# A change to a kernel

A Trainium2 kernel in raw Bass. Each change is traced through the code before it is run; then its result is given, and at the end why.

## The inputs

From the reference program:

~~~python
D_MODEL = 1024
BATCH = 1
SEQ = 1024
DEPTH = 2
DEC_BATCH = 8
DEC_SEQ = 8
PAST_LEN = 1024
PAGE_SIZE = 128
RWKV_HEADS = 12
RWKV_HS = 64
W_RWKV = RWKV_HEADS * RWKV_HS
LORA_W = 64
LORA_A = 64
LORA_V = 32
LNX_EPS = 64e-5
SHIFT_FIRST = 3 * W_RWKV + LORA_W + LORA_A
SHIFT_REST = SHIFT_FIRST + LORA_V
DIFF_HEADS = 6
DIFF_HD = 64
W_DIFF = DIFF_HEADS * 2 * DIFF_HD
MEM_TOKENS = 256
MEM_HEADS = 4
MEM_HD = 64
W_MEM = MEM_HEADS * MEM_HD
MIX = W_RWKV + W_MEM
ROPE_THETA = 10000.0
Q_BLOCK = 128
NORM_EPS = 1e-6
NEG_INF = -1e30
kernel_name = "yoco_rwkv7_diffattn_mem_decoder_step"
~~~

The reference program's inputs, by name, type and shape:

~~~text
x_prompt: float32 [1, 1024, 1024]
x_sample: float32 [8, 8, 1024]
mem_prompt: float32 [1, 256, 1024]
state_wkv: float32 [1, 8, 12, 64, 64]
state_shift: float32 [1, 8, 1024]
cache_k: float32 [80, 128, 6, 2, 64]
cache_v: float32 [80, 128, 6, 128]
cache_mem_k: float32 [2, 8, 256, 4, 64]
cache_mem_v: float32 [2, 8, 256, 4, 64]
page_table: int32 [8, 8]
norm_g: float32 [2, 1024]
a_w_in_first: float32 [1024, 3712]
a_mu_first: float32 [2432]
a_w_in_rest: float32 [0, 1024, 3744]
a_mu_rest: float32 [0, 2464]
a_w0: float32 [1, 768]
a_w_up: float32 [1, 64, 768]
a_a0: float32 [1, 768]
a_a_up: float32 [1, 64, 768]
a_v0: float32 [0, 768]
a_v_up: float32 [0, 32, 768]
a_k_k: float32 [1, 768]
a_k_a: float32 [1, 768]
a_r_k: float32 [1, 768]
a_lnx_g: float32 [1, 768]
a_lnx_b: float32 [1, 768]
kv_norm_g: float32 [1024]
kv_w: float32 [1024, 1536]
kv_k_g: float32 [64]
b_w_in: float32 [1, 1024, 2048]
b_q_g: float32 [1, 64]
b_lam: float32 [1, 4, 64]
b_subln_g: float32 [1, 128]
mem_norm_g: float32 [2, 1024]
mem_w_kv: float32 [2, 1024, 512]
mem_k_g: float32 [2, 64]
mem_q_g: float32 [2, 64]
w_out: float32 [2, 1024, 1024]
~~~

## The kernel

This version passes the check below. Parts that the changes do not touch are left out, as marked.

~~~python
import math
from contextlib import ExitStack
import numpy as np
import concourse.bass as bass
from concourse import mybir
F32 = mybir.dt.float32
I32 = mybir.dt.int32
ALU = mybir.AluOpType
ACT = mybir.ActivationFunctionType
X = mybir.AxisListType.X
P = 128
D = 1024
KC = D // P
SEQ = 1024
NT = SEQ // P
B = 8
TS = 8
NS = B * TS
TT = SEQ + NS
TX = TT + B
NTILE = NT + 1
# ... lines 22 to 25 left out
DH = 6
# ... lines 27 to 33 left out
LEAD = 220
# ... lines 35 to 39 left out
    parts, at = {}, 0
# ... lines 41 to 115 left out
class Stage:
# ... lines 117 to 134 left out
    def sems(self, names):
        return [self.sem(x) for x in names.split()]
# ... lines 137 to 158 left out
    at, w = _VEC[name]
    return vecs[:, at:at + w] if i is None else vecs[:, at + i:at + i + 1]
def row(rows, name, a=0, b=None):
    at, w = _ROW[name]
    return rows[:, at + a:at + (w if b is None else b)]
def const_view(const, name):
    part, at, w = _AT[name]
# ... lines 166 to 172 left out
def front(nc, i, mem, base, vecs, eps, masks, rows, x_sb, xT, wide, bank, omu, lora, up, rw_w, mkT, mv, spare, spare2, out_k, out_v, shifts):
    FIRST = 5
    GROUPED = [range(0, FIRST), range(FIRST, NTILE)]
    with Stage(nc, "front") as st:
# ... lines 177 to 192 left out
        prev = spare[:, :, :].rearrange("p k t -> p (k t)")[:, 0:SEQ + 1]
# ... lines 194 to 299 left out
        def _(act):
# ... lines 301 to 352 left out
            for j, (a, b) in enumerate(COLS):
                ps, mu = wide[:, LEAD + a:LEAD + b], vec(vecs, "mu", 18)
# ... lines 355 to 376 left out
        def _(dve):
# ... lines 378 to 433 left out
            for j, (a, b) in enumerate(COLS):
                dve.wait_ge(scaled, j + 1)
                ps, omu_ = wide[:, LEAD + a:LEAD + b], omu[:, 18:19]
                e = min(b, SEQ)
                ins = nc.vector.scalar_tensor_tensor(out=lora[:, a:e], in0=ps[:, 0:e - a], scalar=omu_, in1=prev[:, a:e], op0=ALU.mult,
                                                     op1=ALU.add)
                if j == 2:
                    ins = nc.vector.scalar_tensor_tensor(out=lora[:, SEQ:TT].rearrange("p (b t) -> p b t", b=B),
                                                         in0=ps[:, SEQ - a:TT - a].rearrange("p (b t) -> p b t", b=B), scalar=omu_,
                                                         in1=prev_s[:, :, 0:TS], op0=ALU.mult, op1=ALU.add)
                ins.then_inc(mixed, 1)
CH = 64
NCHUNK = TT // CH
NPC = NCHUNK - 1
GROUPS = NPC // 4
# ... lines 449 to 455 stand in the diff
FILL = [range(s * len(PARTS) // SLOTS, (s + 1) * len(PARTS) // SLOTS) for s in range(SLOTS)]
NPIECE = len(PIECES)
TAIL = [(kind, c, j) for kind in "QSE" for c in range(2) for j in range(len(COL3))]
# ... lines 459 to 469 left out
def ended(step):
    return ended_in(step, FILL, PARTS, lambda i: DEPTH_OF.get(PIECES[i][0], 1) - 1)
def tail_ended(step):
    return ended_in(step, TFILL, TPARTS, lambda i: 0 if TAIL[i][0] == "S" else KC - 1)
def rwkv_pairs(nc, w_in, state_d, new_state_p, new_state_s, const, vecs, rows, omu, xT, wide, bank, lora, up, w, mq, y_m, y_last, y_d, lent, lent_d):
# ... lines 475 to 480 left out
    with Stage(nc, "rwkv") as st:
        prev_s = st.sb("prev_s", [P, B, TS + 1])
        kT, rT, vT, aT = mq[:, 0, :], mq[:, 1, :], y_m[:, 0, :], y_m[:, 1, :]
        beT, kaT = [st.sb(n, [P, TT]) for n in ("beT", "kaT")]
        sig = st.sb("sig", [P, TT])
        dinv = st.sb("dinv", [P, TT])
        dec = st.sb("dec", [P, NPC, CH + 1])
        dec_s = st.sb("dec_s", [P, B, TS + 1])
        gT = [st.sb("gT", [P, TT]), y_last]
# ... lines 490 to 514 left out
        kkT = dd[:, :, :].rearrange("p n t -> p (n t)")
        prev = mm_[:, :, :].rearrange("p n t -> p (n t)")
# ... lines 517 to 520 left out
        lent_out, lent_back, sums_ready, factors_ready, first_ready, copied, joined = st.sems(
            "lent_out lent_back sums_ready factors_ready first_ready copied joined")
        (s0_loaded, hv_ready, piece_done, prev_ready, mix_read, th_read, h_read, g_tanh, gate_read, sq_ready, sig_ready,
         cum_ready, dec_ready, rn_ln, rn_ready, prep_ready, filled, tok_turned, tok_ready, bonus_mm, bonus_ready, values_mm, ov_ready, am_mm, am_ready,
# ... lines 525 to 527 left out
         y_turned, y_gated, y_stored, tail_mm, tail_q, tail_sq, tail_ln, tail_rn, tail_tanh, tail_gate, dve_chain, act_chain, pool_chain) = st.sems(
            "s0_loaded hv_ready piece_done prev_ready mix_read th_read h_read g_tanh gate_read sq_ready sig_ready "
            "cum_ready dec_ready rn_ln rn_ready prep_ready filled tok_turned tok_ready bonus_mm bonus_ready values_mm ov_ready am_mm am_ready "
# ... lines 531 to 542 left out
        W_CHUNK = {"K": 6, "R": 0, "V": 12, "G": 21}
        KH = KC // 2
        CW = COL3[0][1]
        U2, U3 = u_own[:, 0], u_own[:, 1]
        F2, F3 = f_own[:, 0], f_own[:, 1]
        U4 = [t[:, 0:2 * CW].rearrange("p (k c) -> p k c", k=2) for t in lent]
        F4 = [t[:, 2 * CW:2 * CW + 2 * P].rearrange("p (k c) -> p k c", k=2) for t in lent]
        X12 = xT[:, 0:KH, CW:2 * CW]
# ... lines 551 to 560 stand in the diff
        def psum_piece(i):
            if PIECES[i][0] in "XY":
                return 0, CW, wide[:, (4 + i % 4) * 512:(4 + i % 4) * 512 + CW]
            a, b = COL3[int(PIECES[i][1])]
            if PIECES[i][0] in "WAH":
# ... lines 566 to 571 left out
        def chunks(t):
            return t[:, 0:SEQ].rearrange("p (n t) -> p n t", t=CH)
        def samples(t):
            return t[:, SEQ:TT].rearrange("p (b t) -> p b t", t=TS)
        def group(g):
            return slice(4 * g, 4 * g + 4) if g < GROUPS else slice(NPC, NCHUNK)
        def level_bank(g):
            return bank[:, (4, 5, 6, 2)[g], 0:4 * CH].rearrange("p (u t) -> p u t", t=CH) if g < GROUPS else bank[:, 7, 0:CH].unsqueeze(1)
# ... lines 580 to 590 left out
        def _(sp):
            for d, t in zip(lent_d, lent):
                sp.dma_start(d, t).then_inc(lent_out, 16)
            sp.dma_start(lent_d[2].rearrange("p (k c) -> p k c", k=KH), X12).then_inc(lent_out, 16)
            for q in range(PAIRS):
# ... lines 596 to 602 stand in the diff
                sp.dma_start(s0[:, :, :], state_d[:, 2 * q:2 * q + 2, :, :].rearrange("b h i j -> (h i) b j")).then_inc(s0_loaded, 16)
            for i, c in enumerate((19, 20, 27, 28)):
                if i < 2:
                    sp.wait_ge(piece_done, piece(PAIRS - 1, ("Y6", "G2")[i]))
# ... lines 607 to 616 left out
        def _(pool):
# ... lines 618 to 631 left out
            def store_y(p):
                pool.wait_ge(y_gated, 3 * (p + 1))
                pool.dma_start(y_d[:, p, :], gT[p % 2][:, :]).then_inc(y_stored, 16)
            one = const_view(const, "id2").unsqueeze(1)
            link(nc.gpsimd.memset(stat[:, 2, :], -0.5))
            link(nc.gpsimd.memset(am[:, :, :, :], 0.0))
            nc.gpsimd.tensor_copy(am[:, :, 0, :], bcast(one, [P, NCHUNK, CH])).then_inc(filled, 1)
            nc.gpsimd.tensor_copy(first[:, :, :], bcast(one, [P, NCHUNK, CH])).then_inc(filled, 1)
# ... lines 640 to 650 left out
        def _(pe):
            def turned(out, src, d):
                return pe.matmul(out, src, ident[d, d], start=True, stop=True)
# ... lines 654 to 660 stand in the diff
                    pe.wait_ge(joined, 14 * q + 7 * "XY".index(kind) + READ_BY[j])
                elif kind in "WA":
                    pe.wait_ge(th_read, 6 * q + 2 * j + "WA".index(kind) + 1)
                elif kind == "H":
# ... lines 665 to 667 left out
            def projection_part(q, x):
                i, k = PARTS[x]
                kind = PIECES[i][0]
# ... lines 671 to 673 left out
                if kind in JOBS:
                    load = JOBS.index(kind)
# ... lines 676 to 678 left out
                    if k == KC - 1:
                        mm.then_inc(piece_done, 1)
                elif kind in "XY":
                    n, j = 2 * q + "XY".index(kind), int(PIECES[i][1])
                    if k == 0 and j == 0 and kind == "Y":
# ... lines 684 to 691 left out
                    if k == KH - 1:
                        mm.then_inc(piece_done, 1)
                elif kind == "H":
                    pe.wait_ge(sq_ready, q + 1)
                    pe.matmul(out, headsum, kkT[:, a:b], start=True, stop=True).then_inc(piece_done, 1)
                else:
                    d = half["WA".index(kind)]
                    pe.matmul(out, up[d, q * P:(q + 1) * P], lora[d, a:b], start=True, stop=True).then_inc(piece_done, 1)
# ... lines 700 to 789 left out
            def middle(p):
                pe.wait_ge(mix_read, 6 * (p + 1))
# ... lines 792 to 804 left out
                pe.wait_ge(prep_ready, p + 1)
# ... lines 806 to 959 left out
        def _(act):
            link = Chain(act, act_chain)
            act.wait_ge(hv_ready, 1)
            def scaled(q, i):
                kind = PIECES[i][0]
# ... lines 965 to 983 stand in the diff
                a, b, ps = psum_piece(i)
                act.wait_ge(piece_done, NPIECE * q + i + 1)
                nc.scalar.activation(out[:, a:min(b, TT)], ps[:, 0:min(b, TT) - a], ACT.Tanh, scale=0.5, bias=bias).then_inc(done, 1)
            def tail_read(i):
                kind, c, j = TAIL[i]
                a, b, ps = tail_piece(i)
# ... lines 990 to 994 left out
                if kind == "S":
                    nc.scalar.activation(q_sq[c][:, a:b], ps, ACT.Ln, scale=1.0 / HS, bias=eps_tile(nc)[:, 0:1]).then_inc(tail_ln, 1)
                else:
                    nc.scalar.activation(y_m[:, c, a:b], ps, ACT.Tanh, scale=0.5).then_inc(tail_tanh, 1)
            def feed(q, n):
                if q == PAIRS:
                    if TAIL.index(("S", 1, 2)) in tail_ended(n - 1):
# ... lines 1002 to 1007 left out
                for i in ended(n):
                    kind = PIECES[i][0]
                    if kind in "KRV":
                        scaled(q, i)
                    elif kind == "W":
                        tanh(q, i, sig, hv[:, 0, q:q + 1], th_read)
                    elif kind == "A":
                        tanh(q, i, aT, hv[:, 1, q:q + 1], th_read)
                    elif kind == "G":
# ... lines 1017 to 1035 stand in the diff
                    nc.scalar.activation(dinv[:, :], cum[:, :], ACT.Exp, scale=W_GATE).then_inc(dec_ready, 1)
                if n == 11:
                    act.wait_ge(h_read, 3 * (q + 1))
                    nc.scalar.activation(rnT[:, :], rnT[:, :], ACT.Ln).then_inc(rn_ln, 1)
# ... lines 1040 to 1044 left out
            for p in range(PAIRS):
# ... lines 1046 to 1052 left out
                nc.scalar.copy(v_tok[:, NPC, :], bank[:, 7, CH:2 * CH])
                nc.scalar.copy(tok[:, :, NPC, :], bank[:, 7, 2 * CH:4 * CH].rearrange("p (c i) -> p c i", c=2)).then_inc(tok_ready, 1)
# ... lines 1055 to 1097 left out
        def _(dve):
# ... lines 1099 to 1101 left out
            nc.vector.memset(dec[:, :, 0:1], 1.0)
# ... lines 1103 to 1106 left out
            nc.vector.tensor_scalar(hv[:, 1, :], vec(vecs, "a0"), 0.5, None, ALU.mult).then_inc(hv_ready, 1)
            dve.wait_ge(hv_ready, 1)
            def mixed(q, i):
                kind = PIECES[i][0]
# ... lines 1111 to 1119 stand in the diff
            def mixed_sums(q, kind, out, n):
                s = omu[:, W_CHUNK[kind] + q:W_CHUNK[kind] + q + 1]
                if kind == "K":
                    dve.wait_ge(gate_read, 2 * q)
# ... lines 1124 to 1134 stand in the diff
                dve.wait_ge(piece_done, NPIECE * q + i + 1)
                dve.wait_ge(copied, 2 * q + 1 + "XY".index(kind))
                for out, src, after in (((c12, c11, 0),), ((c22, c12, 1),), ((c11, c11, 1),), ((c21, c22, 2),), ((c22, c22, 4), (c12, c12, 4)),
                                        ((c12, c12, 6),))[j - 1]:
                    if after:
# ... lines 1140 to 1146 stand in the diff
                        dve.wait_ge(w_loaded[side], 16 * n)
                    dve.wait_ge(piece_done, piece(q, "X6") if kind == "Y" else piece(q - 1, "Y6"))
                else:
                    dve.wait_ge(lent_out, 48)
                link(nc.vector.tensor_tensor(F3, one[:, 0:KH, :], two[:, 0:KH, :], ALU.subtract))
                link(nc.vector.tensor_tensor(F2, two[:, KH:KC, :], F3, ALU.subtract))
                for part in range(2):
                    k = slice(2 * part, 2 * part + 2)
# ... lines 1155 to 1162 stand in the diff
                x11, x21, x22 = xT[:, 0:KH, 0:CW], xT[:, KH:KC, 0:CW], xT[:, KH:KC, CW:2 * CW]
                link(nc.vector.tensor_tensor(U3, x22, X12, ALU.subtract))
                link(nc.vector.tensor_tensor(U2, U3, x11, ALU.add))
                dve.wait_ge(lent_out, 48)
# ... lines 1167 to 1172 left out
            def tail_read(i):
                kind, c, j = TAIL[i]
                a, b, ps = tail_piece(i)
                if kind == "Q":
                    dve.wait_ge(tail_mm, i + 1)
                    nc.vector.tensor_copy(mq[:, c, a:b], ps).then_inc(tail_q, 1)
                elif kind == "E":
# ... lines 1180 to 1185 left out
                    nc.vector.scalar_tensor_tensor(out=y_m[:, c, a:b], in0=y_m[:, c, a:b], scalar=1.0, in1=ps,
                                                   op0=ALU.add, op1=ALU.mult).then_inc(tail_gate, 1)
            def feed(q, n):
                if q == PAIRS:
                    for i in tail_ended(n):
                        tail_read(i)
                    return
                ar = arT[:, :]
# ... lines 1194 to 1216 stand in the diff
                    elif kind == "H":
                        dve.wait_ge(piece_done, NPIECE * q + i + 1)
                        nc.vector.tensor_scalar(rnT[:, a:b], ps, 1e-24, None, ALU.max).then_inc(h_read, 1)
                    elif kind == "G":
                        e = min(b, TT)
                        dve.wait_ge(g_tanh, 2 * q + 2)
                        nc.vector.scalar_tensor_tensor(out=gT[q % 2][:, a:e], in0=gT[q % 2][:, a:e], scalar=1.0, in1=ps[:, 0:e - a],
                                                       op0=ALU.add, op1=ALU.mult).then_inc(gate_read, 1)
                    if PIECES[i] == "A2":
                        dve.wait_ge(sig_ready, q + 1)
                        keep = const_view(const, "keep")
                        nc.vector.tensor_copy(chunks(dinv), bcast(keep.unsqueeze(1), [P, NPC, CH]))
                        link(nc.vector.tensor_copy(samples(dinv), bcast(keep[:, 0:TS].unsqueeze(1), [P, B, TS])))
                        nc.vector.tensor_tensor_scan(cum[:, :], dinv[:, :], sig[:, :], 0.0, ALU.mult, ALU.add).then_inc(cum_ready, 1)
                if n == 11:
                    dve.wait_ge(dec_ready, q + 1)
                    dve.wait_ge(mix_read, 6 * q + 4)
                    nc.vector.tensor_tensor(ar[:, 0:11, 1, :], chunks(rT)[:, 0:11, :], dec[:, 0:11, 1:CH + 1], ALU.mult)
                    nc.vector.tensor_tensor(ar_s[1], samples(rT), dec_s[:, :, 1:TS + 1], ALU.mult)
                    nc.vector.tensor_copy(pc[:, q % 2, 0:NPC], dec[:, :, CH])
                    nc.vector.tensor_copy(pc[:, q % 2, NPC:NPC + B], dec_s[:, :, TS])
                if n == 12:
                    dve.wait_ge(th_read, 6 * (q + 1))
                    link(nc.vector.tensor_scalar(kaT[:, :], aT[:, :], hv[:, 3, q:q + 1], hv[:, 2, q:q + 1], ALU.mult, ALU.add))
                    link(nc.vector.tensor_tensor(kaT[:, :], kT[:, :], kaT[:, :], ALU.mult))
                if n == 13:
                    link(nc.vector.scalar_tensor_tensor(out=prT[:, :], in0=rT[:, :], scalar=vec(vecs, "r_k", q), in1=kaT[:, :],
                                                        op0=ALU.mult, op1=ALU.mult))
                    dve.wait_ge(rn_ready, q + 1)
                    link(nc.vector.scalar_tensor_tensor(out=kkT, in0=kT[:, :], scalar=vec(vecs, "k_k", q), in1=rnT[:, :],
                                                        op0=ALU.mult, op1=ALU.mult))
                if n == 14:
                    kkc = kkT.rearrange("p (n t) -> p n t", t=CH)
                    nc.vector.scalar_tensor_tensor(out=ar[:, 0:NPC - 2, 0, :], in0=kkc[:, 0:NPC - 2, :], scalar=-1.0, in1=dec[:, 0:NPC - 2, 0:CH],
                                                   op0=ALU.mult, op1=ALU.mult)
# ... lines 1252 to 1265 stand in the diff
                nc.vector.tensor_scalar(stat[:, 0, :], stat[:, 0, :], 1.0 / HS, None, ALU.mult).then_inc(mean_ready, 1)
            def variances(p):
                dve.wait_ge(oc_ready, p + 1)
                nc.vector.tensor_reduce(stat[:, 1, :], o_sq, X, ALU.add).then_inc(var_ready, 1)
            def gated(p, part):
                a, b = 512 * part, min(512 * part + 512, TT)
                g = gT[p % 2][:, a:b]
# ... lines 1273 to 1291 left out
            for p in range(PAIRS):
                if p >= 1:
                    means(p - 1)
                for f in range(NFILL):
                    dve.wait_ge(am_mm, NFILL * p + f + 1)
                    ps = bank[:, decay_bank(f), :]
                    if f < 8:
                        two = slice(2 * f, 2 * f + 2)
                        ps = ps.rearrange("p (n c) -> p n c", n=2)
# ... lines 1301 to 1310 left out
                for lev, b in enumerate(LEVELS):
                    steps = [(k, g) for k, (lv, g) in enumerate(STEPS) if lv == lev]
                    for k, g in steps:
                        n = 4 if g < GROUPS else 1
                        dve.wait_ge(m_mm, NLEV * p + k + 1)
                        nc.vector.tensor_tensor(mm_[:, group(g), :], level_bank(g),
                                                bcast(const_view(const, f"pair{b}").unsqueeze(1), [P, n, CH]), ALU.mult).then_inc(m_ready, 1)
# ... lines 1318 to 1376 left out
class MemoryQueries:
# ... lines 1378 to 1380 left out
        self.nc, self.w_d, self.chunks, self.w, self.xT, self.gain, self.mq_g, self.headsum, self.wide, self.mqT, self.gates = (
            nc, w_d, chunks, w, xT, gain, mq_g, headsum, wide, mqT, gates)
# ... lines 1383 to 1388 left out
        at = (LEAD, 1536 + LEAD)[m % 2]
        return self.wide[:, at:at + TT]
    def load(self, sp, n):
        if n == 3:
            sp.wait_ge(self.ready, 1)
        sp.dma_start(self.w[n].rearrange("p k c -> p (k c)"), self.w_d[self.chunks[n]]).then_inc(self.w_loaded[n], 16)
# ... lines 1395 to 1400 left out
        kind, c = self.JOBS[m]
# ... lines 1402 to 1419 left out
        kind, c = self.JOBS[m]
# ... lines 1421 to 1441 left out
        kind, c = self.JOBS[m]
# ... lines 1443 to 1520 left out
class PromptGates:
    def __init__(self, nc, w_d, chunks, w, gain, xT, bank):
        self.nc, self.w_d, self.chunks, self.w, self.gain, self.xT, self.bank = nc, w_d, chunks, w, gain, xT, bank
# ... lines 1524 to 1530 left out
    def piece(self, u):
        c, j = self.units[u]
        a, b = COL3[j]
        b = min(b, TT)
        return c, a, b, self.bank[:, 5 + 2 * (u % 2), 0:b - a]
    def begin_ahead(self, st):
        self.w_ahead = [st.sem(f"gate_w_loaded{n}") for n in range(2)]
    def load_ahead(self, sp):
        for c in range(2):
            sp.dma_start(self.w[:, c, :, :].rearrange("p k c -> p (k c)"), self.w_d[self.chunks[c]]).then_inc(self.w_ahead[c], 16)
# ... lines 1541 to 1547 left out
    def loads(self, sp):
        for c in range(2, len(self.chunks)):
            sp.wait_ge(self.unit_mm, 3 * (c - 1))
            sp.dma_start(self.w[:, c % 2, :, :].rearrange("p k c -> p (k c)"), self.w_d[self.chunks[c]]).then_inc(self.w_loaded[c % 2], 16)
# ... lines 1552 to 1568 left out
    def act(self, act, point):
        for x in self.share[point]:
            u, k = self.parts[x]
            if k == KC - 1:
                c, a, b, ps = self.piece(u)
                act.wait_ge(self.unit_mm, u + 1)
                self.nc.scalar.activation(self.gates[c][:, a:b], ps, ACT.Tanh, scale=0.5).then_inc(self.tanh_ready, 1)
    def dve(self, dve, point):
        for x in self.share[point]:
            u, k = self.parts[x]
            if k == KC - 1:
                c, a, b, ps = self.piece(u)
                g = self.gates[c][:, a:b]
                dve.wait_ge(self.tanh_ready, u + 1)
                self.nc.vector.scalar_tensor_tensor(out=g, in0=g, scalar=1.0, in1=ps, op0=ALU.add, op1=ALU.mult).then_inc(self.read, 1)
def memory_attention(nc, name, layer, mqT, mkT, mv, cmk, cmv, gates, const, bank, between, scratch=None, ahead=()):
# ... lines 1585 to 1589 left out
    with Stage(nc, name) as st:
# ... lines 1591 to 1593 left out
        kT = both[:, :].rearrange("p (b c t) -> p b c t", b=B, c=2)
# ... lines 1595 to 1733 left out
        def _(act):
# ... lines 1735 to 1755 left out
            def samples():
                for b in range(B):
                    act.wait_ge(turned, b + 1)
                    nc.scalar.copy(kT[:, b, :, :].rearrange("p c t -> p (c t)"), bank[:, b % 2, :]).then_inc(kT_ready, 1)
# ... lines 1760 to 1959 left out
def keys_values_queries(nc, kv_w, q_w, vecs, rows2, const, ident, xT, bank, KT, QT, V, w0, lam, subs, mem, gates, room, k_out, v_out):
    W = 384
# ... lines 1962 to 1964 left out
    with Stage(nc, "kvq") as st:
# ... lines 1966 to 1981 left out
        two = st.sb("two", [P, 2])
# ... lines 1983 to 2061 left out
        def _(pool):
# ... lines 2063 to 2066 left out
            for i, (kind, half) in enumerate(GRP):
                if i >= 1 and GRP[i - 1][0] == "k":
                    pool.wait_ge(rot_ready, CHUNKS * (NORMED.index(i - 1) + 1))
# ... lines 2070 to 2084 left out
        def _(pe):
            def turn_tile(g, n):
                j = NTILE * g + n
                r = rows_of(n)
                if g == 2:
                    pe.wait_ge(rot_ready, CHUNKS * g + (CHUNKS if n == NT else 1 + LAST_ORDER.index(n % ROWS)))
# ... lines 2091 to 2103 left out
            def row_pair(i, m):
                x = ROWS * (i - 1) + m
                weights = w[i % 2]
                def X(row, half):
# ... lines 2108 to 2156 left out
        def _(act):
# ... lines 2158 to 2237 left out
            nc.scalar.activation(two[:, :], two[:, :], ACT.Exp).then_inc(exp_ready, 1)
# ... lines 2239 to 2245 left out
        def _(dve):
# ... lines 2247 to 2252 left out
            nc.vector.tensor_reduce(two[:, :], prod[:, :, :], X, ALU.add).then_inc(summed, 1)
# ... lines 2254 to 2287 left out
            def sums(i, m):
# ... lines 2289 to 2291 left out
                def add(out, one, j):
# ... lines 2293 to 2295 left out
                    nc.vector.tensor_tensor(out, one, part_bank(x, j), ALU.add).then_inc(added, 1)
# ... lines 2297 to 2380 left out
def prompt_attention(nc, KT, QT, V, lam, causal, ident, wide, bank, scratch, pages_d, pages, cache_k, kp):
# ... lines 2382 to 2385 left out
    with Stage(nc, "attn") as st:
# ... lines 2387 to 2513 left out
        def _(dve):
            link = Chain(dve, dve_chain)
            def maxima(m, is_big):
# ... lines 2517 to 2521 left out
                nc.vector.tensor_reduce(mx[:, :], s, X, ALU.max, negate=True).then_inc(mxb_ready if is_big else mxs_ready, 1)
# ... lines 2523 to 2544 left out
class PromptOutputs:
# ... lines 2546 to 2559 left out
    def square(self, act, h):
        if h >= 2:
            act.wait_ge(self.summed, h - 1)
        self.nc.scalar.activation(self.sq[:, h % 2, :], self.QT[:, h, 0:SEQ], ACT.Square).then_inc(self.squared, 1)
# ... lines 2564 to 2717 left out
def sample_attention(nc, pages, kp, cache_k, cache_v, KT, QT, V, lam, subs, gates, const, ident, bank, wide, scratch, spare, more, heads, between):
    R = DH * 2 * TS
    W = DH * TS
# ... lines 2721 to 2724 left out
    KR, VR, TR = PAGES, 8, 3
    NPG = B * PAGES
    isc, join, own8 = (const_view(const, x) for x in ("isc", "join", "own8"))
    with Stage(nc, "samp") as st:
        at = (VR - 2) * 768
        vp = [flat[:, n * 768:(n + 1) * 768] for n in range(VR - 2)] + [more[:, n * 768:(n + 1) * 768] for n in range(2)]
        kT = flat[:, at:at + 2 * TR * 384].rearrange("p (r h c) -> p r h c", r=TR, h=2)
# ... lines 2732 to 2740 left out
        joined = st.sb("joined", [R, W])
# ... lines 2742 to 2777 left out
        def _(pe):
# ... lines 2779 to 2809 left out
            def turn_weights(b):
# ... lines 2811 to 2813 left out
                pe.matmul(bank[0:NS, 6, PAGES * W:(PAGES + 1) * W], new_probs[:, :], joined[:, :], start=True, stop=True).then_inc(w_mm, 1)
# ... lines 2815 to 2857 left out
        def _(act):
            link = Chain(act, act_chain)
            heads.square(act, 0)
            for b in range(B):
                for pg in range(PAGES):
# ... lines 2863 to 2866 left out
                    nc.scalar.copy(kT[:, g % TR, 0, :], bank[:, 4, 0:H3 * P]).then_inc(act_out, 1)
# ... lines 2868 to 2878 left out
        def _(dve):
# ... lines 2880 to 2890 left out
            for b in range(B):
                before = slice((b - 1) * TS, b * TS)
                for pg in range(PAGES):
# ... lines 2894 to 2897 left out
                    nc.vector.tensor_copy(kT[:, g % TR, 1, :], bank[:, 5, 0:H3 * P]).then_inc(dve_out, 1)
# ... lines 2899 to 2920 left out
                nc.vector.tensor_scalar(joined[:, :], join[0:R, :], ls[:, 0:1], None, ALU.mult).then_inc(join_ready, 1)
# ... lines 2922 to 2933 left out
            nc.vector.tensor_reduce(ss[:, :], squares.rearrange("p (s e) -> p s e", s=4), X, ALU.add).then_inc(ss_ready, 1)
# ... lines 2935 to 2947 left out
def build(nc, ins, outs):
    with ExitStack() as ctx:
# ... lines 2950 to 2971 left out
        with ExitStack() as c2:
            lora = c2.enter_context(nc.sbuf_tensor("lora", [P, TT], F32))
            up = c2.enter_context(nc.sbuf_tensor("up", [P, 6 * P], F32))
            omu = c2.enter_context(nc.sbuf_tensor("omu", [P, 19], F32))
# ... lines 2976 to 3003 left out
        V = sb("V", [P, NTILE, 768])
# ... lines 3005 to 3075 left out
~~~

## The check

Each version is built for the chip and then run in the instruction-level simulator with its race detector on. The run must end, and the outputs must be finite and agree with the reference within bounds. A version can fail by a data race, a semaphore race, a deadlock, NaN or inf, wrong values, a read of memory that it has not written, or a refusal by the build. The simulator fills memory that was never written with NaN and refuses most reads of bytes that still belong to an earlier tile.

## Change 1, to the kernel above

~~~diff
--- before.py
+++ after.py
@@ -449,7 +449,7 @@
 LEVELS = [2, 4, 8, 16, 32]
 STEPS = [(lev, g) for lev in range(len(LEVELS)) for g in range(GROUPS + 1) if g < GROUPS or LEVELS[lev] < TS]
 COL3 = [(0, 384), (384, 768), (768, TX)]
-PIECES = ("K2 R2 " + " ".join(f"X{j}" for j in range(7)) + " W0 A0 W1 A1 W2 A2 V2 H0 H1 H2 " + " ".join(f"Y{j}" for j in range(7)) + " G2").split()
+PIECES = ("K2 W0 A0 X0 X1 W1 A1 X2 X3 W2 A2 X4 X5 X6 R2 V2 H0 H1 H2 " + " ".join(f"Y{j}" for j in range(7)) + " G2").split()
 DEPTH_OF = {**{c: KC for c in "KRVG"}, **{c: KC // 2 for c in "XY"}}
 PARTS = [(i, k) for i, name in enumerate(PIECES) for k in range(DEPTH_OF.get(name[0], 1))]
 SLOTS = 3 * NPC
@@ -551,10 +551,9 @@
         READ_BY = (0, 1, 2, 3, 4, 6, 7)
         def piece(q, name):
             return NPIECE * q + PIECES.index(name) + 1
-        def sides_of(kind):
-            return (w[:, 0], w[:, 1]) if kind == "X" else (w[:, 1], w[:, 0])
+        SIDES = (w[:, 1], w[:, 0])
         def product(kind, j, k):
-            one, two = sides_of(kind)
+            one, two = SIDES
             x = [[xT[:, half * KH + k, part * CW:(part + 1) * CW] for part in range(2)] for half in range(2)]
             return ((one[:, k, :], x[0][0]), (F2[:, k, :], U2[:, k, :]), (F3[:, k, :], U3[:, k, :]), (one[:, KH + k, :], x[1][0]),
                     (two[:, KH + k, :], U4[k // 2][:, k % 2, :]), (two[:, k, :], x[0][1]), (F4[k // 2][:, k % 2, :], x[1][1]))[j]
@@ -596,7 +595,7 @@
                 for i, job in enumerate(JOBS):
                     if 4 * q + i < 2:
                         continue
-                    sp.wait_ge(piece_done, piece(q, "X6") if i >= 2 else piece(q - 1, ("Y6", "G2")[i]))
+                    sp.wait_ge(piece_done, piece(q, ("X6", "R2")[i - 2]) if i >= 2 else piece(q - 1, ("Y6", "G2")[i]))
                     sp.dma_start(w[:, i % 2, :, :].rearrange("p k c -> p (k c)"), w_in[W_CHUNK[job] + q]).then_inc(w_loaded[i % 2], 16)
                 if q >= 1:
                     sp.wait_ge(stored, 32 * q)
@@ -654,7 +653,7 @@
             def wait_read(q, i):
                 kind, j = PIECES[i][0], int(PIECES[i][1])
                 if kind in "KRV":
-                    pe.wait_ge(mix_read, 6 * q + (1, 2, 5)["KRV".index(kind)])
+                    pe.wait_ge(mix_read, 6 * q + (1, 4, 5)["KRV".index(kind)])
                 elif kind in "XY" and j == 0:
                     pe.wait_ge(copied, 2 * q + 1 + "XY".index(kind))
                 elif kind in "XY":
@@ -965,19 +964,19 @@
                 a, b, ps = psum_piece(i)
                 mu = vec(vecs, "mu", W_CHUNK[kind] + q)
                 act.wait_ge(piece_done, NPIECE * q + i + 1)
-                act.wait_ge(mix_read, 6 * q + (0, 1, 4)["KRV".index(kind)])
+                act.wait_ge(mix_read, 6 * q + (0, 3, 4)["KRV".index(kind)])
                 nc.scalar.activation(prev[:, 1 + a:1 + SEQ], ps[:, 0:SEQ - a], ACT.Copy, scale=mu)
                 nc.scalar.activation(prev_s[:, :, 1:TS + 1], ps[:, SEQ - a:TT - a].rearrange("p (b t) -> p b t", b=B), ACT.Copy, scale=mu)
                 nc.scalar.activation(prev_s[:, :, 0], ps[:, TT - a:TX - a], ACT.Copy, scale=mu).then_inc(prev_ready, 1)
             def first_copy(q, i):
                 kind = PIECES[i][0]
-                out = kT if kind == "X" else gT[q % 2]
+                out = rT if kind == "X" else gT[q % 2]
                 act.wait_ge(piece_done, NPIECE * q + i + 1)
                 if kind == "Y" and q >= 2:
                     act.wait_ge(y_stored, 16 * (q - 1))
                 nc.scalar.copy(out[:, 0:CW], psum_piece(i)[2]).then_inc(copied, 1)
             def scaled_sums(q, kind, src, n):
-                act.wait_ge(joined, 14 * q + 7 * ("KRV".index(kind) // 2 + 1))
+                act.wait_ge(joined, 14 * q + {"K": 5, "R": 7, "V": 12}[kind])
                 act.wait_ge(mix_read, 6 * q + n - 1)
                 nc.scalar.activation(prev[:, 1:1 + 2 * CW], src[:, 0:2 * CW], ACT.Copy, scale=vec(vecs, "mu", W_CHUNK[kind] + q)).then_inc(prev_ready, 1)
             def tanh(q, i, out, bias, done):
@@ -1017,19 +1016,22 @@
                         tanh(q, i, gT[q % 2][:, :], 0.0, g_tanh)
                     elif PIECES[i] in ("X0", "Y0"):
                         first_copy(q, i)
+                    elif PIECES[i] == "X5":
+                        scaled_sums(q, "K", kT, 2)
                     elif PIECES[i] == "X6":
-                        scaled_sums(q, "K", kT, 3)
-                        scaled_sums(q, "R", rT, 4)
-                        act.wait_ge(mix_read, 6 * q + 3)
+                        scaled_sums(q, "R", rT, 3)
+                        act.wait_ge(mix_read, 6 * q + 2)
                         nc.scalar.activation(kkT, kT[:, :], ACT.Square, scale=vec(vecs, "k_k", q)).then_inc(sq_ready, 1)
+                    elif PIECES[i] == "Y5":
+                        scaled_sums(q, "V", vT, 6)
                     elif PIECES[i] == "Y6":
-                        scaled_sums(q, "V", vT, 6)
+                        act.wait_ge(joined, 14 * q + 14)
                         act.wait_ge(mix_read, 6 * q + 6)
                         nc.scalar.activation(prev[:, 0:2 * CW], gT[q % 2][:, 0:2 * CW], ACT.Tanh, scale=0.5).then_inc(g_tanh, 1)
                     if PIECES[i] == "A2":
                         act.wait_ge(th_read, 6 * q + 5)
                         nc.scalar.activation(sig[:, :], sig[:, :], ACT.Copy, scale=0.5, bias=0.5).then_inc(sig_ready, 1)
-                if n == 10:
+                if n == 9:
                     act.wait_ge(cum_ready, q + 1)
                     nc.scalar.activation(dec[:, :, 1:CH + 1], chunks(cum), ACT.Exp, scale=-W_GATE)
                     nc.scalar.activation(dec_s[:, :, 1:TS + 1], samples(cum), ACT.Exp, scale=-W_GATE)
@@ -1111,9 +1113,11 @@
                 m = "KRV".index(kind)
                 out, s = (kT, rT, vT)[m], omu[:, W_CHUNK[kind] + q:W_CHUNK[kind] + q + 1]
                 a, b, ps = psum_piece(i)
-                dve.wait_ge(prev_ready, 6 * q + (1, 2, 5)[m])
-                nc.vector.tensor_copy(out[:, a:a + 1], ps[:, 0:1])
-                nc.vector.scalar_tensor_tensor(out=out[:, a + 1:SEQ], in0=ps[:, 1:SEQ - a], scalar=s, in1=prev[:, a + 1:SEQ],
+                dve.wait_ge(prev_ready, 6 * q + (1, 4, 5)[m])
+                if kind != "R":
+                    nc.vector.tensor_copy(out[:, a:a + 1], ps[:, 0:1])
+                at = a + (kind != "R")
+                nc.vector.scalar_tensor_tensor(out=out[:, at:SEQ], in0=ps[:, at - a:SEQ - a], scalar=s, in1=prev[:, at:SEQ],
                                                op0=ALU.mult, op1=ALU.add)
                 nc.vector.scalar_tensor_tensor(out=samples(out), in0=ps[:, SEQ - a:TT - a].rearrange("p (b t) -> p b t", b=B),
                                                scalar=s, in1=prev_s[:, :, 0:TS], op0=ALU.mult, op1=ALU.add).then_inc(mix_read, 1)
@@ -1124,11 +1128,12 @@
                     link(nc.vector.memset(prev[:, 0:1], 0.0))
                 dve.wait_ge(prev_ready, 6 * q + n)
                 dve.wait_ge(mix_read, 6 * q + n - 1)
-                nc.vector.scalar_tensor_tensor(out=out[:, 0:2 * CW + 1], in0=out[:, 0:2 * CW + 1], scalar=s, in1=prev[:, 0:2 * CW + 1],
+                e = 2 * CW + (kind != "R")
+                nc.vector.scalar_tensor_tensor(out=out[:, 0:e], in0=out[:, 0:e], scalar=s, in1=prev[:, 0:e],
                                                op0=ALU.mult, op1=ALU.add).then_inc(mix_read, 1)
             def joins(q, i):
                 kind, j = PIECES[i][0], int(PIECES[i][1])
-                one, two = (kT, rT) if kind == "X" else (gT[q % 2], vT)
+                one, two = (rT, kT) if kind == "X" else (gT[q % 2], vT)
                 c11, c12, c21, c22 = one[:, 0:CW], one[:, CW:2 * CW], two[:, 0:CW], two[:, CW:2 * CW]
                 n = 14 * q + 7 * "XY".index(kind)
                 ps = psum_piece(i)[2]
@@ -1140,7 +1145,7 @@
                         dve.wait_ge(joined, n + after)
                     nc.vector.tensor_tensor(out, src, ps, ALU.add).then_inc(joined, 1)
             def weight_sums(q, kind):
-                one, two = sides_of(kind)
+                one, two = SIDES
                 n = 2 * q + "XY".index(kind)
                 if n >= 1:
                     for side in range(2):
@@ -1155,8 +1160,8 @@
                     ins = nc.vector.tensor_tensor(F4[part], one[:, KH + 2 * part:KH + 2 * part + 2, :], F2[:, k, :], ALU.subtract)
                 ins.then_inc(factors_ready, 1)
             def first_sum(q, kind):
-                one, two = sides_of(kind)
-                dve.wait_ge(piece_done, piece(q, "R2" if kind == "X" else "V2"))
+                one, two = SIDES
+                dve.wait_ge(piece_done, piece(q, "K2" if kind == "X" else "V2"))
                 dve.wait_ge(factors_ready, 2 * q + 1 + "XY".index(kind))
                 nc.vector.tensor_tensor(two[:, 0:KH, :], two[:, 0:KH, :], two[:, KH:KC, :], ALU.add).then_inc(first_ready, 1)
             def token_sums():
@@ -1194,23 +1199,33 @@
                 ar_s = [ar[:, NPC, c, :].rearrange("p (b t) -> p b t", t=TS) for c in range(2)]
                 if n == 0:
                     weight_sums(q, "X")
+                if n == 15:
+                    kkc = kkT.rearrange("p (n t) -> p n t", t=CH)
+                    nc.vector.tensor_tensor(ar[:, 11:NPC, 1, :], chunks(rT)[:, 11:NPC, :], dec[:, 11:NPC, 1:CH + 1], ALU.mult)
+                    nc.vector.scalar_tensor_tensor(out=ar[:, NPC - 2:NPC, 0, :], in0=kkc[:, NPC - 2:NPC, :], scalar=-1.0,
+                                                   in1=dec[:, NPC - 2:NPC, 0:CH], op0=ALU.mult, op1=ALU.mult)
+                    nc.vector.tensor_tensor(kaT[:, :], kaT[:, :], dinv[:, :], ALU.mult)
+                    nc.vector.scalar_tensor_tensor(out=beT[:, :], in0=beT[:, :], scalar=0.5, in1=dinv[:, :], op0=ALU.mult,
+                                                   op1=ALU.mult).then_inc(prep_ready, 1)
                 for i in ended(n):
                     kind = PIECES[i][0]
                     a, b, ps = psum_piece(i)
                     if kind in "KRV":
                         mixed(q, i)
-                        if kind in "RV":
+                        if kind in "KV":
                             if kind == "V":
                                 weight_sums(q, "Y")
-                            first_sum(q, "X" if kind == "R" else "Y")
+                            first_sum(q, "X" if kind == "K" else "Y")
                     elif kind in "XY":
                         if PIECES[i][1] != "0":
                             joins(q, i)
+                        if PIECES[i] == "X5":
+                            mixed_sums(q, "K", kT, 2)
                         if PIECES[i] == "X6":
-                            mixed_sums(q, "K", kT, 3)
-                            mixed_sums(q, "R", rT, 4)
+                            mixed_sums(q, "R", rT, 3)
+                        if PIECES[i] == "Y5":
+                            mixed_sums(q, "V", vT, 6)
                         if PIECES[i] == "Y6":
-                            mixed_sums(q, "V", vT, 6)
                             dve.wait_ge(g_tanh, 2 * q + 1)
                             nc.vector.scalar_tensor_tensor(out=gT[q % 2][:, 0:2 * CW], in0=prev[:, 0:2 * CW], scalar=1.0, in1=gT[q % 2][:, 0:2 * CW],
                                                            op0=ALU.add, op1=ALU.mult).then_inc(gate_read, 1)
@@ -1252,14 +1267,6 @@
                     nc.vector.scalar_tensor_tensor(out=ar_s[0], in0=kkT[:, SEQ:TT].rearrange("p (b t) -> p b t", t=TS), scalar=-1.0,
                                                    in1=dec_s[:, :, 0:TS], op0=ALU.mult, op1=ALU.mult)
                     link(nc.vector.scalar_tensor_tensor(out=beT[:, :], in0=aT[:, :], scalar=1.0, in1=kkT, op0=ALU.add, op1=ALU.mult))
-                if n == 15:
-                    kkc = kkT.rearrange("p (n t) -> p n t", t=CH)
-                    nc.vector.tensor_tensor(ar[:, 11:NPC, 1, :], chunks(rT)[:, 11:NPC, :], dec[:, 11:NPC, 1:CH + 1], ALU.mult)
-                    nc.vector.scalar_tensor_tensor(out=ar[:, NPC - 2:NPC, 0, :], in0=kkc[:, NPC - 2:NPC, :], scalar=-1.0,
-                                                   in1=dec[:, NPC - 2:NPC, 0:CH], op0=ALU.mult, op1=ALU.mult)
-                    nc.vector.tensor_tensor(kaT[:, :], kaT[:, :], dinv[:, :], ALU.mult)
-                    nc.vector.scalar_tensor_tensor(out=beT[:, :], in0=beT[:, :], scalar=0.5, in1=dinv[:, :], op0=ALU.mult,
-                                                   op1=ALU.mult).then_inc(prep_ready, 1)
             def means(p):
                 dve.wait_ge(o_ready, 3 * (p + 1))
                 link(nc.vector.tensor_reduce(stat[:, 0, :], o_all[:, :, :], X, ALU.add))
~~~

### Trace

1. The hunks, in order.
- `PIECES` is reordered. W and A pieces move between the X pieces, and R2 moves behind X6. Piece indices set `piece_done` counts and `wide` banks `4 + i % 4`.
- `sides_of` becomes `SIDES = (w[:, 1], w[:, 0])` for both kinds.
- SP loads G after R2 instead of after X6.
- `wait_read` and `mixed` give R `mix_read`/`prev_ready` number 4 instead of 2, and `scaled` waits `mix_read` 3 instead of 1.
- `first_copy` and `joins` for X use rT as `one` and kT as `two`.
- `scaled_sums` waits `joined` 5, 7 or 12. The K sums move to X5 and the V sums to Y5.
- ACT's `dec` block moves from n == 10 to n == 9.
- R no longer copies column 768, and its sums end at 768.
- `first_sum` for X follows K2.
- DVE's n == 15 block moves in front of the `ended(n)` loop.

2. Schedule. NPC = 16 and SLOTS = 48. PARTS holds 32 + 56 + 9 = 97 entries. Taking three slots per step (`ended_in` is left out), the bounds are 0, 6, 12, 18, 24, 30, 36, 42, 48, 54, 60, 66, 72, 78, 84, 90, 97. Pieces then end as follows:
- K2, W0, A0 in step 1; X0, X1 in step 2; W1, A1, X2 in step 3.
- X3, W2, A2 in step 4; X4 in step 5; X5, X6 in step 6.
- R2 in step 8; V2, H0, H1 in step 9; H2, Y0 in step 10.
- Y5, Y6 in step 14; G2 in step 15.

3. Algebra. K and V sit in `w[:, 0]`, R and G in `w[:, 1]`. Now `one` is R, joined into rT, and `two` is K, joined into kT; for Y it is G into gT and V into vT. Products and destinations agree. `first_sum` overwrites `two[:, 0:KH]`, which is K, after `piece(q, "K2")`. R2 later needs raw R, and `weight_sums` writes only F2, F3 and F4. R is intact.

4. Does `joined` 5 complete kT? X increments run: j1 c12 (1), j2 c22 (2), j3 c11 (3), j4 c21 (4), j5 c22 (5) and c12 (6), j6 c12 (7). kT owns c21 and c22, final at 4 and 5. vT is final at 7 + 5 = 12, which the table states. X6 and Y6 touch only c12 of rT or gT. This closes.

5. Counters for q = 0. `prev_ready` is K2 1, X5 2, X6 3, R2 4, V2 5, Y5 6. `mix_read` has the same order. The waits (1, 4, 5), n = 2, 3, 6 and ACT's (0, 3, 4) match. The same numbers hold with 6q added. For X5 and X6 ACT waits `joined` 5, DVE waits `prev_ready` 2, ACT waits `joined` 7 and `mix_read` 2, DVE waits `prev_ready` 3. There is no cycle. Y5 and Y6 have the same form: V sums, then `joined` 14, `mix_read` 6 and `g_tanh`.

6. Column 768 of rT: who supplies `prev[:, 768]`? `scaled_sums` for R writes `prev[:, 1:769]`, so it holds mu·r[767] before mixing. `scaled` for R2 writes only from 769. `mixed` reads from `at = 768`, with `ps[:, 0:...]`. The sums end at 768, before R2 fills that column. K and V still copy the raw column first and mix it in sums of width 769. The values are right.

7. ACT now writes `rT[:, 0:CW]` in X0. The last DVE reads of rT in the previous pair are in the n == 15 block, before `prep_ready`. PE's `middle` waits `prep_ready, p + 1` before later pieces, and X0's `piece_done` reaches ACT. The same path covers aT, now written in step 1. The storage of `cum` and `rnT` is left out, so an alias reached by the earlier scan cannot be tested.

8. `dec` at n == 9: `cum_ready` comes from A2, some steps earlier. DVE issues that scan after the previous pair's reads of `dec` and `dinv`. DVE at n == 11 still waits `dec_ready` and `mix_read` 6q + 4, which now means R2. This closes.

9. SP. V's load into `w[:, 0]` waits X6, and X6 follows X5, the last user of K. G's load waits R2, the last user of R. The counts 14 and 15 rise in order. `weight_sums(q, "Y")` waits 16·(2q + 1) on both sides. No cycle appears.

10. X0's weights. X0 now reads `w[:, 1]`, and R2 with its load wait stands behind it. The only printed special case is `if k == 0 and j == 0 and kind == "Y":`, whose body is left out. K2 can cover only `w[:, 0]`. For q ≥ 1 DVE waits both `w_loaded` in `weight_sums(q, "X")` at n == 0. X0 starts at part 10, the third slot of step 1. If PE's recurrence takes a DVE result issued after feed(q, 0), the load is ordered before X0. X1 is likely safe through `factors_ready` or K2's `mix_read`. X0 depends on left-out recurrence lines, so this stays open.

11. The moved n == 15 block. It writes `ar[:, 11:NPC, 1, :]` and `ar[:, NPC-2:NPC, 0, :]`, which include chunk 15. During the same steps PE runs pair q − 1 from the same single-buffered `arT`. Before the change, the `ended(n)` loop came first. TensorE's matmuls complete in program order, by the Trainium skill's TensorE page, so a wait in that loop on `piece_done` put every earlier matmul before the write.

12. What remains of that order? The other early writes keep a strict limit: n == 11 writes chunks 0:11, and n == 14 writes 0:14, never chunk n itself. Only n == 15 writes its own chunk. After the change, no printed wait in `feed(q, 15)` precedes the write to chunk 15. `prep_ready` orders later PE work only. If DVE's recurrence step takes the product of `ar` chunk 15 before calling `feed`, the write is safe; if `feed` comes first, PE's read and DVE's write are unordered. Those lines are left out.

13. The other operands of the moved block (kaT, beT, dinv, kkT, rT) were already overwritten or finished by n ≤ 14, and none depends on G2. `gT` is not read there. The order can matter only for `arT`.

14. PSUM. X banks are now 7, 4, 7, 4, 7, 4, 5. The bank choice of W, A and H and the reuse wait are in left-out lines; `wait_read` keeps a reader count for each kind, and its numbers match step 5.

15. Weighing. Counts, algebra and deadlock paths close. Two orders stay open: X0 against R's load, which lost an explicit wait, and the chunk 15 write of `arT` against PE's reads. The second is the heavier one, because the limits at n == 11 and n == 14 suggest that chunk n is not yet released inside `feed(q, n)`. Neither is certain from the printed lines. If the version fails, the forecast is a data race in the first pair overlapped with a recurrence.

Verdict before the run: it fails with a data race (chance of passing: 50 in 100).

### Result

The version passed the check. It also gave the right result on a Trainium2 chip.

## Why change 1 passed

A near version deadlocked:

~~~text
DeadlockException: Deadlock detected!
simulate(): machine quiescent with 10 timeline(s) still parked — deadlock:
  Core 0: DVE waits for PE, PE waits for ACT, ACT waits for DVE.
  Core 0: DVE is stuck at I-9547 (TensorScalarPtr, kernel.py:1347): rwkv_y_mm (Sem154) is 8 and must be >= 9. PE I-1801 (Matmult, kernel.py:942) would add 1, but comes 10 instructions after I-1788, where PE is stuck; 87 more instructions would add to it.
  Core 0: PE is stuck at I-1788 (Matmult, kernel.py:696): rwkv_sq_ready (Sem126) is 1 and must be >= 2. ACT I-8310 (Activation, kernel.py:1024) would add 1, but comes 4 instructions after I-8304, where ACT is stuck; 4 more instructions would add to it.
[cut]
~~~

From that version to this one (the hunks that bear on the fault; 14 others are left out):

~~~diff
--- before.py
+++ after.py
@@ -450,5 +450,5 @@
 STEPS = [(lev, g) for lev in range(len(LEVELS)) for g in range(GROUPS + 1) if g < GROUPS or LEVELS[lev] < TS]
 COL3 = [(0, 384), (384, 768), (768, TX)]
-PIECES = ("W0 A0 W1 A1 W2 A2 K2 R2 " + " ".join(f"X{j}" for j in range(7)) + " H0 H1 H2 V2 " + " ".join(f"Y{j}" for j in range(7)) + " G2").split()
+PIECES = ("K2 W0 A0 X0 X1 W1 A1 X2 X3 W2 A2 X4 X5 X6 R2 V2 H0 H1 H2 " + " ".join(f"Y{j}" for j in range(7)) + " G2").split()
 DEPTH_OF = {**{c: KC for c in "KRVG"}, **{c: KC // 2 for c in "XY"}}
 PARTS = [(i, k) for i, name in enumerate(PIECES) for k in range(DEPTH_OF.get(name[0], 1))]
@@ -1018,11 +1017,14 @@
                     elif PIECES[i] in ("X0", "Y0"):
                         first_copy(q, i)
+                    elif PIECES[i] == "X5":
+                        scaled_sums(q, "K", kT, 2)
                     elif PIECES[i] == "X6":
-                        scaled_sums(q, "K", kT, 3)
-                        scaled_sums(q, "R", rT, 4)
-                        act.wait_ge(mix_read, 6 * q + 3)
+                        scaled_sums(q, "R", rT, 3)
+                        act.wait_ge(mix_read, 6 * q + 2)
                         nc.scalar.activation(kkT, kT[:, :], ACT.Square, scale=vec(vecs, "k_k", q)).then_inc(sq_ready, 1)
+                    elif PIECES[i] == "Y5":
+                        scaled_sums(q, "V", vT, 6)
                     elif PIECES[i] == "Y6":
-                        scaled_sums(q, "V", vT, 6)
+                        act.wait_ge(joined, 14 * q + 14)
                         act.wait_ge(mix_read, 6 * q + 6)
                         nc.scalar.activation(prev[:, 0:2 * CW], gT[q % 2][:, 0:2 * CW], ACT.Tanh, scale=0.5).then_inc(g_tanh, 1)
~~~

The easiest place to break was the distance from X6 to H0 in `PIECES`. H starts with `pe.wait_ge(sq_ready, q + 1)`. ACT raises `sq_ready` only in its X6 branch, after the waits on `joined` and `mix_read` that DVE fills in `feed(q, n)`.

In the near version X6 is parts 46 to 49 and H0 to H2 are parts 50 to 52. With three slots a step (`ended_in` is not printed), step 8 holds parts 48 to 53, so X6 ends and all of H stands in the same step. The message fits. PE stops at the `headsum` matmul with `rwkv_sq_ready` at 1, needing 2, so q = 1. DVE stops at `rwkv_y_mm` 8, needing 9, the ninth step's product, which PE issues 10 instructions later. ACT stops 4 instructions before the Square, likely in the K sums waiting on `joined`. So DVE waits for PE's product of the step before it reaches X6's joins, and PE waits on those joins through ACT.

Here `X6 R2 V2 H0` puts X6 at parts 38 to 41, step 6, and H0 at part 58, step 9. The joins and the Square belong to earlier feeds. The rule comes from the code's in-order streams and the message.

The trace in hindsight. Step 15 went wrong. What steps 11 and 12 state of the writes is true, and step 12 left both outcomes open. Step 15 then read the limits `ar[:, 0:11, ...]` and `0:NPC - 2` as signs that chunk n is not released inside `feed(q, n)`. Those slices show what was written early, not what was released. The message shows DVE waiting for the ninth `y_mm` while ACT, short of X6's Square of step 8, waits for DVE; so the product of chunk n is likely waited for before `feed(q, n)`, which would cover chunk 15.

No step visited `pe.wait_ge(sq_ready, q + 1)`. Step 2 had the needed numbers, X6 in step 6 and H0 in step 9, but the searches for a cycle in step 5, among ACT and DVE, and in step 9, over SP's loads, left this PE wait out. Step 15's statement that the deadlock paths close was therefore not earned, though it came true. Reading step 2 against that wait would have closed the main deadlock risk.

Step 10 left X0 against R's load open. The passing version has that access, and its run showed no race; the ordering line is not printed.

To carry over. When projection pieces are reordered inside an interleaved recurrence, compute for each PE wait on an ACT or DVE result which step produces it. It must be a step whose feed does not stand behind a later PE instruction.
